# A change to a kernel

A Trainium2 kernel in raw Bass. Each change is traced through the code before it is run; then its result is given, and at the end why.

## The inputs

From the reference program:

~~~python
D_MODEL = 1024
BATCH = 1
SEQ = 128
DEPTH = 1
DEC_BATCH = 1
DEC_SEQ = 256
PAST_LEN = 128
GRID_W = 64
D_SSM = 512
SSM_GROUP = 16
N_SSM_GROUPS = D_SSM // SSM_GROUP
SSM_STATE = 64
N_DIR = 2
D_GMLP = D_MODEL - D_SSM
GMLP_HEADS = 4
GMLP_HEAD_DIM = D_GMLP // GMLP_HEADS
CHUNK = 128
D_MIX = D_SSM + D_GMLP
D_IN = D_SSM + 2 * D_GMLP
N_EXPERTS = 16
N_EXPERT_GROUPS = 4
EXPERTS_PER_GROUP = N_EXPERTS // N_EXPERT_GROUPS
TOP_K = 2
D_EXPERT = 512
N_MOD = 6
EPS = 1e-6
DT_MIN = 1e-3
DT_MAX = 1e-1
kernel_name = "hybrid_s5_gmlp_grouped_moe_diffusion_step"
~~~

The reference program's inputs, by name, type and shape:

~~~text
x_prompt: float32 [1, 128, 1024]
x_sample: float32 [1, 256, 1024]
c: float32 [1, 1024]
state_ssm_re: float32 [1, 1, 2, 32, 64]
state_ssm_im: float32 [1, 1, 2, 32, 64]
c_ctx: float32 [1024]
norm1_w: float32 [1, 1024]
norm2_w: float32 [1, 1024]
w_mod: float32 [1, 1024, 6144]
b_mod: float32 [1, 6144]
w_in: float32 [1, 1024, 1536]
ssm_a_re: float32 [1, 2, 32, 64]
ssm_a_im: float32 [1, 2, 32, 64]
ssm_log_dt: float32 [1, 2, 32]
ssm_b_re: float32 [1, 2, 32, 64, 16]
ssm_b_im: float32 [1, 2, 32, 64, 16]
ssm_c_re: float32 [1, 2, 32, 16, 64]
ssm_c_im: float32 [1, 2, 32, 16, 64]
ssm_d: float32 [1, 512]
w_glu: float32 [1, 512, 512]
gmlp_ln_w: float32 [1, 512]
gmlp_ln_b: float32 [1, 512]
gmlp_w_s: float32 [1, 4, 128, 128]
gmlp_b_s: float32 [1, 4, 128]
w_out: float32 [1, 1024, 1024]
router_w: float32 [1024, 16]
router_b: float32 [16]
w_gate: float32 [1, 16, 1024, 512]
w_up: float32 [1, 16, 1024, 512]
w_down: float32 [1, 16, 512, 1024]
final_norm_w: float32 [1024]
~~~

## The kernel

This version passes the check below. Parts that the changes do not touch are left out, as marked.

~~~python
from contextlib import ExitStack
import concourse.bass as bass
from concourse import mybir
F32 = mybir.dt.float32
I32 = mybir.dt.int32
U32 = mybir.dt.uint32
ALU = mybir.AluOpType
ACT = mybir.ActivationFunctionType
AX = mybir.AxisListType
P = 128
D = 1024
KD = D // P
DS = 512
NT = 3
# ... lines 15 to 23 left out
NE = 16
DE = 512
PAIRS = 2 * NT * P
HALF = 64
# ... lines 28 to 30 left out
PASSES = 6
# ... lines 32 to 37 left out
class Steps:
# ... lines 39 to 44 left out
    def settle(self, n=None):
        self.eng.wait_ge(self.sem, self.n if n is None else n)
def build(nc, io):
    ctx = ExitStack()
    with ctx:
        sems = {}
        def S(name):
            if name not in sems:
                sems[name] = ctx.enter_context(nc.semaphore(name))
            return sems[name]
# ... lines 55 to 61 left out
        wts = ctx.enter_context(nc.sbuf_tensor("wts", [P, 8], F32))
        src_u = ctx.enter_context(nc.sbuf_tensor("src_u", [P, 8], U32))
        psum = ctx.enter_context(nc.psum_tensor("psum", [P, 8, 512], F32))
        bank = [psum[:, i, :] for i in range(8)]
        def view(off, *dims):
            n = 1
            for x in dims:
                n *= x
            v = arena[:, off:off + n]
            if len(dims) == 2:
                v = v.rearrange("p (a b) -> p a b", a=dims[0])
            if len(dims) == 3:
                v = v.rearrange("p (a b c) -> p a b c", a=dims[0], b=dims[1])
            if len(dims) == 4:
                v = v.rearrange("p (a b c d) -> p a b c d", a=dims[0], b=dims[1], c=dims[2])
            return v
        def slot(s):
            return s * UNIT
        F = 9 * UNIT
        X = view(F, NT, D)
# ... lines 82 to 100 left out
        made = [view(slot(6) + 512 * i, Q, 16) for i in range(4)]
        prod1 = view(F + 10800, Q, 16)
        prod2 = view(F + 11312, Q, 16)
        Bt = view(slot(7), 2, Q, P)
        V = view(slot(5), 2, 32, ROWS)
        turned_re = view(F + 9776, 2, GP, 32)
        turned_im = view(F + 10800, 2, GP, 32)
        def row_pair(f, b):
            step = 32 * ROWS + b - f
            return arena[:, slot(5) + f:slot(5) + f + 2 * step].rearrange("p (d s) -> p d s", d=2)[
                :, :, 0:31 * ROWS + 1:ROWS].rearrange("p d (i g) -> p d i g", i=2)
        prm = slot(6) + 2176
# ... lines 113 to 115 left out
        wsraw = view(slot(2), HEADS, P)
        wsT = view(slot(2) + 512, HEADS, P)
        wout = [view(slot(7), KD, 512), view(slot(8), KD, 512)]
        g1rows = view(F + 6176, 2, D)
        abrows = view(F + 9776, 2, 2, D)
        mrow1 = arena[0:2, slot(8):slot(8) + 2048]
# ... lines 122 to 128 stand in the diff
        hTs = view(F + 3072, KD, READ)
        xs = view(F + 10752, 2, KD, HALF)
        first_rows = view(F + 12544, 512)
        hiddenT = view(F + 11776, 256)
        sg = view(F + 12032, 256)
# ... lines 134 to 145 stand in the diff
            return view(slot(b), 2, KD, DE), view(slot(b + 2), 4, D)
        cur = [F + 14928]
        def small(*dims):
            n = 1
            for x in dims:
                n *= x
            v = view(cur[0], *dims)
            cur[0] += n
            assert cur[0] <= F + 16128
            return v
        ident = small(P)
        vecT = small(P)
# ... lines 158 to 163 stand in the diff
        Tim = small(2, 2, GP)
        dt1, dt2 = small(2, 2, GP), small(2, 2, GP)
        pt1, pt2 = small(2, 2, GP), small(2, 2, GP)
        st = small(32)
# ... lines 168 to 173 left out
        def temp(*dims):
# ... lines 175 to 179 left out
            assert pc[0] <= slot(7)
# ... lines 181 to 198 left out
        modd = nc.dram_tensor("modulation_rows", (6, 2, D), F32, kind="Internal").ap()
# ... lines 200 to 234 left out
        tri = rtemp(P)
        ones = rtemp(P)
        desc = rtemp(NE)
        sig, sel, r1, r2 = (rtemp(NT, NE) for _ in range(4))
        above, equal = (view(F + 14080 + 192 * i, 12, 4, 4) for i in range(2))
        chosen_row = view(F + 14464, NT * NE + NE + 1)
        mk = view(F + 14464, NT, NE)
        before = view(F + 14544, 3 * NE + 1)
# ... lines 243 to 245 left out
        g1, g2, g3, g4 = (rtemp(NT, 4) for _ in range(4))
# ... lines 247 to 253 left out
        sgm = view(slot(6), 4, TOK)
        xtmp = view(F + 6176 + 2048, 512)
        def turn(p, e):
            return e * PASSES + p
# ... lines 258 to 263 stand in the diff
            def prologue_unit(i):
                n = 2 if i < 4 else KD
                sp.dma_start(view(slot(place[i]), n, UNIT // n), units[i][2]).then_inc(unit_sem(i)[0], 16)
            for i in range(2):
                sp.dma_start(dtr[32 * i:32 * i + 32, 0:2],
                             io["ssm_log_dt"][0].rearrange("d (g t) -> (d g) t", t=2)).then_inc(S("dt_in"), 16)
            for i, name in enumerate(("ssm_b_re", "ssm_b_im")):
                sp.dma_start(rawB[32 * i:32 * i + 32, :],
                             io[name][0].rearrange("d (g t) n h -> (d g) (t n h)", t=2)).then_inc(S("b_in"), 16)
            prologue_unit(0)
            prologue_unit(1)
            for i, name in enumerate(("ssm_c_re", "ssm_c_im")):
                sp.dma_start(rawC[32 * i:32 * i + 32, :],
                             io[name][0].rearrange("d (g t) h n -> (d g) (t h n)", t=2)).then_inc(S("c_in"), 16)
# ... lines 278 to 289 left out
            sp.dma_start(lnw, io["gmlp_ln_w"][0].partition_broadcast(P)).then_inc(S("ln_in"), 16)
            sp.dma_start(lnb, io["gmlp_ln_b"][0].partition_broadcast(P)).then_inc(S("ln_in"), 16)
            sp.dma_start(bsr, io["gmlp_b_s"][0].partition_broadcast(P)).then_inc(S("ln_in"), 16)
            sp.wait_ge(S("lk_ready"), 1)
            sp.dma_start(wsraw, io["gmlp_w_s"][0].rearrange("h p q -> p h q")).then_inc(S("ws_in"), 16)
# ... lines 295 to 301 left out
            sp.dma_start(wglu, io["w_glu"][0].rearrange("(k p) n -> p k n", p=P)).then_inc(S("wglu_in"), 16)
# ... lines 303 to 309 left out
            def load_down(j, e):
                sp.dma_start(expert_weights(j)[1].unsqueeze(1), wd[:, bass.ds(e, 1), :, :]).then_inc(S(f"dn_in{j}"), 16)
            def expert_at(place):
                return sp.value_load(exp_i[0:1, place:place + 1], min_val=0, max_val=NE - 1)
            def reload(j, place):
                e = expert_at(place)
                sp.wait_ge(S("gated"), (place - 2) * PASSES)
                load_gate_up(j, e)
                sp.wait_ge(S("downed"), (place - 2) * PASSES + 1)
# ... lines 319 to 332 left out
            sp.wait_ge(S("onehots_done"), 1)
# ... lines 334 to 336 left out
            sp.dma_start(expert_weights(2)[0][:, 0:1], wg[:, bass.ds(third, 1), :, :]).then_inc(S("gu_in2"), 16)
            sp.wait_ge(S("hs_ready"), 12)
            sp.dma_start(expert_weights(2)[0][:, 1:2], wu[:, bass.ds(third, 1), :, :]).then_inc(S("gu_in2"), 16)
# ... lines 340 to 352 stand in the diff
                sp.dma_start(dst, statesT[32 * ri:32 * ri + 32, :]).then_inc(S("out_done"), 16)
            for t in range(NT):
                sp.wait_ge(S("final_done"), t + 1)
                dst = io["out_p"][0] if t == 0 else io["out_s"][0, (t - 1) * P:t * P, :]
                sp.dma_start(dst, X[:, t, :]).then_inc(S("out_done"), 16)
            sp.wait_ge(S("out_done"), 16 * 5)
        @block.tensor
        def _(pe):
            mm, tr = nc.tensor.matmul, nc.tensor.transpose
            pe.wait_ge(S("ident_ready"), 1)
            pe.wait_ge(S("a_in"), 2 * 16)
            tr(bank[6][:, 0:64], arow[0:64, :], ident[0:64, 0:64])
            pe.wait_ge(S("adt_done"), 1)
            tr(bank[6][:, 128:192], adrow[0:64, :], ident[0:64, 0:64]).then_inc(S("acol_ready"), 1)
            pe.wait_ge(S("cond_in"), 2 * 16)
            tr(bank[7][:, 0:16], vrows[0:16, :], ident[0:16, 0:16]).then_inc(S("cond_ready"), 1)
            pe.wait_ge(S("b_in"), 32)
            for h in range(16):
                last = tr(bank[h // 8][:, (h % 8) * 64:(h % 8) * 64 + 64],
                          rawB.rearrange("q (n h) -> q h n", h=16)[:, h, :], ident[0:64, 0:64])
# ... lines 373 to 414 left out
            tr(bank[5][:, 96:160], srow[0:64, :], ident[0:64, 0:64]).then_inc(S("vec_ready"), 1)
# ... lines 416 to 455 left out
            for n in range(16):
                if n >= 4:
                    pe.wait_ge(S("v_copied_a") if n % 2 == 0 else S("v_copied_v"), n // 2 - 1)
                for ri in range(2):
                    for j in range(2):
                        q = 2 * n + j
                        c = (2 * ri + j) * NC
                        for g in range(2):
                            half = slice(HALF * g, HALF * g + HALF)
# ... lines 465 to 569 left out
            tr(bank[3][0:64, 0:P], fin.rearrange("p a b -> p (a b)"), ident[:, :]).then_inc(S("states_ready"), 1)
# ... lines 571 to 599 left out
            mm(bank[3][:, NE:NT * NE + NE + 1], ones[:, :], before, start=False, stop=True).then_inc(S("ranks_ready"), 1)
# ... lines 601 to 611 left out
            def gate_up(j, at, fresh, side=0):
                gu = expert_weights(j)[0]
                pe.wait_ge(S("x_staged"), at + 1)
# ... lines 615 to 620 left out
                last.then_inc(S("gated"), 1)
            def down(j, fresh, turned, evacuated):
                dn = expert_weights(j)[1]
                pe.wait_ge(S(f"dn_in{j}"), fresh * 16)
                pe.wait_ge(S("evacuated"), evacuated + 1)
# ... lines 626 to 633 left out
                last.then_inc(S("downed"), 1)
            def transposes(at):
                pe.wait_ge(S("multiplied"), at + 1)
# ... lines 637 to 639 left out
            def skipped(e, done):
                pe.wait_ge(S("gated"), turn(done, e))
                pe.wait_ge(S("crossed"), turn(done, e))
                pe.wait_ge(S("downed"), turn(done, e))
                pe.sem_inc(S("gated"), PASSES - done)
                pe.sem_inc(S("crossed"), PASSES - done)
                pe.sem_inc(S("downed"), PASSES - done)
            def expert_rest(j, e, use):
                n = pe.value_load(n_i[0:1, bass.ds(e, 1)], min_val=0, max_val=NT * P)
                with pe.If(n > HALF):
                    gate_up(j, turn(1, e), None, 1)
                    down(j, use + 1, turn(1, e), turn(0, e))
                    transposes(turn(1, e))
                    with pe.If(n > P):
                        gate_up(j, turn(2, e), None)
                        down(j, use + 1, turn(2, e), turn(1, e))
                        transposes(turn(2, e))
                        with pe.If(n > P + HALF):
                            with pe.Fori(3, PASSES) as q:
                                gate_up(j, q + turn(0, e), None)
                                down(j, use + 1, q + turn(0, e), q + turn(0, e) + -1)
                                transposes(q + turn(0, e))
                        with pe.Else():
                            skipped(e, 3)
                    with pe.Else():
                        skipped(e, 2)
                with pe.Else():
                    skipped(e, 1)
            pe.sem_inc(S("downed"), 1)
            pe.wait_ge(S("placed"), 1)
            for t in range(NT):
                for b in range(2):
                    for h in range(2):
                        k = 4 * h + 2 * b
                        last = mm(bank[2 + 3 * b][HALF * h:HALF * h + HALF, 0:256], places[:, t, :],
# ... lines 675 to 677 left out
            pe.wait_ge(S("first_held"), 2)
            for kk in range(4):
                last = tr(bank[1 - kk // 2][:, kk % 2 * P:kk % 2 * P + P], first_rows[:, kk * P:kk * P + P], ident[:, :])
            last.then_inc(S("first_sorted"), 1)
# ... lines 682 to 692 stand in the diff
                sorted_columns(t)
            pe.wait_ge(S("int_done"), 1)
            pe.wait_ge(S("hs_copied_a"), 6)
            pe.wait_ge(S("hs_copied_v"), 6)
            with pe.Fori(0, 5) as i:
                for j in range(SETS):
                    e = i * SETS + j
                    expert_rest(j, e, i)
# ... lines 701 to 716 stand in the diff
            A = nc.scalar.activation
            a = Steps(act, S("act_own"))
            for i, name in enumerate(("ssm_a_re", "ssm_a_im")):
                act.dma_start(arow[32 * i:32 * i + 32, :],
                              io[name][0].rearrange("d (g t) n -> (d g) (t n)", t=2)).then_inc(S("a_in"), 16)
            for r0, src in ((0, io["c_ctx"].rearrange("(k p) -> k p", p=P)),
                            (8, io["c"][0].rearrange("(k p) -> k p", p=P))):
                act.dma_start(vrows[r0:r0 + 8, :], src).then_inc(S("cond_in"), 16)
            for t in range(NT):
                src = io["x_prompt"][0] if t == 0 else io["x_sample"][0, (t - 1) * P:t * P, :]
                act.dma_start(X[:, t, :], src).then_inc(S("x_in"), 16)
            for r0, src in ((16, io["norm1_w"][0].rearrange("(k p) -> k p", p=P)),
                            (24, io["norm2_w"][0].rearrange("(k p) -> k p", p=P)),
                            (32, io["b_mod"][0].rearrange("(k p) -> k p", p=P))):
# ... lines 731 to 743 left out
            A(st[:, 3:6], st[:, 0:3], ACT.Sqrt, bias=epsc[:, 0:1], scale=1.0 / D).then_inc(S("root_done"), 1)
            act.wait_ge(S("rstd_done"), 1)
            for t in range(NT):
                A(xn[:, t, :], X[:, t, :], ACT.Copy, scale=st[:, 6 + t:7 + t]).then_inc(S("xn_done"), 1)
# ... lines 748 to 768 left out
            for k in range(KD):
# ... lines 770 to 774 left out
                A(h1T[:, k, T0[1]:TOK], b[:, T0[1]:TOK], ACT.Identity, bias=modT[:, 0, 1, k:k + 1],
                  scale=aff1[:, 1, k:k + 1]).then_inc(S("h1_done"), 1)
# ... lines 777 to 779 left out
            for n in range(0, 16, 2):
# ... lines 781 to 786 left out
                A(Bt[:, ri, q:q + 4, :], bank[4 + n % 4][:, :].rearrange("p (a b) -> p a b", a=4),
                  ACT.Copy).then_inc(S("bt_copied_a"), 1)
# ... lines 789 to 792 left out
            act.dma_start(modd[5][:, 0:512], mrow5).then_inc(S("modd_in5"), 16)
# ... lines 794 to 818 left out
            def row_half(i):
# ... lines 820 to 826 left out
                if i == 6:
                    act.wait_ge(S("mrow_done"), 7)
                    act.dma_start(modd[m][:, 512:D], mrow[:, c:c + 512]).then_inc(S("modd_in5"), 16)
                elif i % 2 == 1:
                    act.wait_ge(S("mrow_done"), i + 1)
                    act.dma_start(modd[m], mrow[:, c - 512:c + 512]).then_inc(S(f"modd_in{m}"), 16)
# ... lines 833 to 845 left out
            A(wsT.rearrange("p a b -> p (a b)"), bank[4][:, :], ACT.Copy).then_inc(S("ws_copied"), 1)
# ... lines 847 to 857 left out
            act.dma_start(g1rows.rearrange("p a b -> p (a b)"),
                          modd[2].rearrange("s d -> (s d)").partition_broadcast(P)).then_inc(S("g1_in"), 16)
# ... lines 860 to 865 left out
            for i, m in enumerate((4, 3)):
                act.wait_ge(S(f"modd_in{m}"), 16)
                act.dma_start(abrows[:, i].rearrange("p a b -> p (a b)"),
                              modd[m].rearrange("s d -> (s d)").partition_broadcast(P)).then_inc(S("ab_in"), 16)
                if i == 0:
                    act.dma_start(n2rows, io["norm2_w"][0].partition_broadcast(P)).then_inc(S("ab_in"), 16)
            A(warm[:, 1:2], epsc[:, :], ACT.Sqrt)
            def square(t):
# ... lines 874 to 876 left out
                A(st[:, 3 + t:4 + t], st[:, t:t + 1], ACT.Sqrt, bias=epsc[:, 0:1],
                  scale=1.0 / D).then_inc(S("root2_done"), 1)
            def h2_copy(n):
# ... lines 880 to 883 left out
                A(h2T[:, 4 * h:4 * h + 4, t * P:(t + 1) * P],
                  bank[(2, 4, 2)[t] + h][:, :].rearrange("p (a b) -> p a b", a=4),
                  ACT.Copy).then_inc(S("h2t_copied"), 1)
# ... lines 887 to 895 left out
            A(r1.rearrange("p a b -> p (a b)"), bank[7][:, 0:NT * NE], ACT.Exp, scale=-1.0).then_inc(S("exp_done"), 1)
            A(warm[:, 0:1], epsc[:, :], ACT.Silu)
            act.wait_ge(S("first_ready"), 1)
            A(first_rows[:, 0:256], bank[2][:, 0:256], ACT.Copy).then_inc(S("first_held"), 1)
            act.wait_ge(S("first_sorted"), 1)
            A(xs[:, 0].rearrange("p (h k) j -> p h k j", h=2)[:, :, 0:2, :],
              bank[1][:, 0:256].rearrange("p (k h j) -> p h k j", k=2, h=2), ACT.Copy).then_inc(S("first_staged"), 1)
            def gate(at):
                act.wait_ge(S("gated"), at + 1)
                A(sg[:, :], bank[0][:, 0:256], ACT.Silu).then_inc(S("silued"), 1)
            def sorted_copy(t):
                act.wait_ge(S("hs_ready"), 2 * t + 1)
                A(hTs[:, 0:4, t * P:(t + 1) * P], bank[SORT_BANK[t][0]][:, :].rearrange("p (a b) -> p a b", a=4),
# ... lines 909 to 919 stand in the diff
            act.sem_inc(S("evacuated"), 1)
            act.sem_inc(S("written"), 32)
            act.wait_ge(S("pad_sent"), 48)
            def evacuate(y, downed, before, row):
                act.wait_ge(S("downed"), downed + 1)
                A(ystage[:, y, :], bank[4][:, :], ACT.Copy).then_inc(S("evacuated"), 1)
                act.wait_ge(S("evacuated"), before + 2)
                act.wait_ge(S("written"), before * 32 + 32)
                for h in range(2):
                    act.dma_start(ysd[bass.ds(row, HALF), h * 512:h * 512 + 512],
                                  ystage[HALF * h:HALF * h + HALF, y, :]).then_inc(S("written"), 16)
            def skipped(e, done):
                act.wait_ge(S("silued"), turn(done, e))
                act.wait_ge(S("evacuated"), turn(done, e))
                act.sem_inc(S("silued"), PASSES - done)
                act.sem_inc(S("evacuated"), PASSES - done)
                act.sem_inc(S("written"), 32 * (PASSES - done))
            def expert_rest(e, y):
                n = act.value_load(n_i[0:1, bass.ds(e, 1)], min_val=0, max_val=NT * P)
                A(warm[:, 0:1], epsc[:, :], ACT.Silu)
                with act.If(n > HALF):
                    start = act.value_load(off_i[0:1, bass.ds(e, 1)], min_val=0, max_val=PAIRS - HALF)
                    gate(turn(1, e))
                    evacuate(2, turn(1, e), turn(0, e), start)
                    with act.If(n > P):
                        s1 = act.value_load(off_i[0:1, bass.ds(e, 1)], min_val=0, max_val=PAIRS - P)
                        gate(turn(2, e))
                        evacuate(1 - y, turn(2, e), turn(1, e), s1 + HALF)
                        with act.If(n > P + HALF):
                            s2 = act.value_load(off_i[0:1, bass.ds(e, 1)], min_val=0, max_val=PAIRS - P - HALF)
                            for q in range(3, PASSES):
                                gate(turn(q, e))
                                act.wait_ge(S("written"), turn(q - 1, e) * 32 + 32)
                                evacuate(2, turn(q, e), turn(q - 1, e), s2 + (q - 1) * HALF)
                        with act.Else():
                            skipped(e, 3)
                    with act.Else():
                        skipped(e, 2)
                with act.Else():
                    skipped(e, 1)
# ... lines 960 to 990 stand in the diff
            n = act.value_load(n_i[0:1, LAST:LAST + 1], min_val=0, max_val=NT * P)
# ... lines 992 to 997 stand in the diff
                    gate(turn(2, LAST))
                    hold(1)
                    with act.If(n > P + HALF):
                        s1 = act.value_load(off_i[0:1, LAST:LAST + 1], min_val=0, max_val=PAIRS - P - HALF)
                        for q in range(3, PASSES):
                            send(q - 2, s1 + (q - 2) * HALF)
                            gate(turn(q, LAST))
                            hold(q - 1)
                    with act.Else():
                        act.wait_ge(S("silued"), turn(3, LAST))
# ... lines 1008 to 1037 stand in the diff
                a(A(picked[:, t, 0, :], X[:, t, :], ACT.Square, accum_out=st[:, t:t + 1]))
                a.settle()
                A(st[:, 3 + t:4 + t], st[:, t:t + 1], ACT.Sqrt, bias=epsc[:, 0:1],
                  scale=1.0 / D).then_inc(S("root3_done"), 1)
        @block.vector
        def _(dve):
            V_ = nc.vector
            d = Steps(dve, S("dve_own"))
            def v(ins):
                d(ins)
                d.settle()
            tt, ts, stt, cp = V_.tensor_tensor, V_.tensor_scalar, V_.scalar_tensor_tensor, V_.tensor_copy
# ... lines 1050 to 1052 left out
            tt(adrow[0:64, :].rearrange("q (t n) -> q t n", t=2), arow[0:64, :].rearrange("q (t n) -> q t n", t=2),
               dtr[0:64, 0:2].unsqueeze(2).broadcast_to([64, 2, 64]), ALU.mult).then_inc(S("adt_done"), 1)
# ... lines 1055 to 1057 left out
            dve.sem_inc(S("acol_copied"), 1)
# ... lines 1059 to 1068 left out
            ts(sincos_in, sincos_in, lim, -lim, ALU.min, ALU.max).then_inc(S("phase_done"), 1)
# ... lines 1070 to 1161 left out
            for re, im, power in ((Tre, Tim, pw[:, 4]), (T2re, T2im, pw8)):
                one, other = (power[:, i, :].rearrange("p (d g) -> p d g", d=2) for i in range(2))
# ... lines 1164 to 1181 left out
            dve.sem_inc(S("params_done"), 1)
# ... lines 1183 to 1196 left out
            dve.sem_inc(S("v_init"), 1)
# ... lines 1198 to 1247 left out
            def add_out(n):
# ... lines 1249 to 1254 left out
                tt(X[:, t, c], X[:, t, c], xtmp[:, :], ALU.add).then_inc(S("x1_done"), 1)
# ... lines 1256 to 1273 left out
            flat = "p a b -> p (a b)"
# ... lines 1275 to 1305 left out
            stt(mk.rearrange("p t (g e) -> p (t g) e", e=4), beaten, 1.5,
                g3.rearrange(flat).unsqueeze(2).broadcast_to([P, 12, 4]), ALU.is_lt, ALU.mult).then_inc(S("mk_done"), 1)
# ... lines 1308 to 1310 left out
            tt(before[:, 2 * NE + 1:3 * NE + 1], before[:, NE:2 * NE], mk[:, 2, :], ALU.add).then_inc(S("before_done"), 1)
# ... lines 1312 to 1333 left out
            cp(pos_u[:, 0:6], g1.rearrange(flat)[:, 0:6]).then_inc(S("routed"), 1)
# ... lines 1335 to 1343 left out
            off, cnt, place = sel[:, 1, :], row[:, 1:NE + 1], r2[:, 0, :]
# ... lines 1345 to 1362 left out
            def multiply(at):
                dve.wait_ge(S("silued"), at + 1)
# ... lines 1365 to 1368 left out
            def skipped(e, done):
# ... lines 1370 to 1372 left out
                dve.sem_inc(S("x_staged"), PASSES - max(done, 2))
                dve.sem_inc(S("multiplied"), PASSES - done)
                dve.sem_inc(S("turned"), PASSES - done)
            def expert_rest(e):
                n = dve.value_load(n_i[0:1, bass.ds(e, 1)], min_val=0, max_val=NT * P)
                with dve.If(n > HALF):
                    turn_over(turn(1, e))
                    multiply(turn(1, e))
                    with dve.If(n > P):
                        s1 = dve.value_load(off_i[0:1, bass.ds(e, 1)], min_val=0, max_val=PAIRS - P)
                        stage_x(s1 + P)
                        turn_over(turn(2, e))
                        multiply(turn(2, e))
                        with dve.If(n > P + HALF):
                            s2 = dve.value_load(off_i[0:1, bass.ds(e, 1)], min_val=0, max_val=PAIRS - P - HALF)
                            for q in range(3, PASSES):
                                stage_x(s2 + q * HALF)
                                turn_over(turn(q, e))
                                multiply(turn(q, e))
                        with dve.Else():
                            skipped(e, 3)
                    with dve.Else():
                        skipped(e, 2)
                with dve.Else():
                    skipped(e, 1)
            dve.sem_inc(S("turned"), 1)
# ... lines 1399 to 1403 left out
            d(ts(r2[:, 0, :], cnt, float(HALF), None, ALU.is_gt))
            d(ts(r2[:, 1, :], cnt, float(P), None, ALU.is_gt))
            v(ts(r2[:, 2, :], cnt, float(P + HALF), 3.0, ALU.is_gt, ALU.mult))
            v(tt(r2[:, 0, :], r2[:, 0, :], r2[:, 1, :], ALU.add))
            v(tt(r2[:, 0, :], r2[:, 0, :], r2[:, 2, :], ALU.add))
            v(stt(r2[:, 1, :], r2[:, 0, :], float(HALF), off, ALU.mult, ALU.add))
            v(cp(last_i[:, :], r2[:, 1, :]))
            dve.sem_inc(S("int_done"), 1)
            v(tt(picks, chosen, sig.unsqueeze(1).broadcast_to([P, 2, NT, NE]), ALU.mult))
            v(V_.tensor_reduce(g2.rearrange(flat)[:, 0:6], picks.rearrange("p k t e -> p (k t) e"), AX.X, ALU.add))
            pair = g2.rearrange(flat)
            v(tt(q3[:, 0:NT], pair[:, 0:3], pair[:, 3:6], ALU.add))
# ... lines 1416 to 1444 stand in the diff
            dve.wait_ge(S("hs_copied_a"), 1)
            dve.wait_ge(S("hs_copied_v"), 1)
            stage_x(HALF, 1)
            def to_next(e):
                nxt = dve.value_load(off_i[0:1, bass.ds(e + 1, 1)], min_val=0, max_val=PAIRS)
                stage_x(nxt)
                turn_over(turn(PASSES, e))
# ... lines 1452 to 1455 left out
            dve.wait_ge(S("hs_copied_a"), 6)
            dve.wait_ge(S("hs_copied_v"), 6)
            dve.wait_ge(S("pad_done"), 1)
# ... lines 1459 to 1464 stand in the diff
                y0, y1 = picked[:, t, 0, :], picked[:, t, 1, :]
                stt(y0, y1, wts[:, 3 + t:4 + t], y0, ALU.mult, ALU.add).then_inc(S("join_step"), 1)
                dve.wait_ge(S("join_step"), n + 1)
                tt(y0, y0, g2rows[:, min(t, 1), :], ALU.mult).then_inc(S("join_step"), 1)
                dve.wait_ge(S("join_step"), n + 2)
                tt(X[:, t, :], X[:, t, :], y0, ALU.add).then_inc(S("join_step"), 1)
            def skip_last(done):
# ... lines 1472 to 1474 left out
                dve.sem_inc(S("x_staged"), PASSES - max(done, 2))
                dve.sem_inc(S("multiplied"), PASSES - done)
                dve.sem_inc(S("turned"), PASSES - done)
            n = dve.value_load(n_i[0:1, LAST:LAST + 1], min_val=0, max_val=NT * P)
            with dve.If(n > HALF):
                turn_over(turn(1, LAST))
                with dve.If(n > P):
                    s1 = dve.value_load(off_i[0:1, LAST:LAST + 1], min_val=0, max_val=PAIRS - P)
# ... lines 1483 to 1486 left out
                    with dve.If(n > P + HALF):
                        s2 = dve.value_load(off_i[0:1, LAST:LAST + 1], min_val=0, max_val=PAIRS - P - HALF)
                        for q in range(3, PASSES):
                            stage_x(s2 + q * HALF)
                            turn_over(turn(q, LAST))
                            multiply(turn(q, LAST))
# ... lines 1493 to 1527 stand in the diff
            for t in range(NT):
                dve.wait_ge(S("root3_done"), t + 1)
                v(V_.reciprocal(st[:, 6 + t:7 + t], st[:, 3 + t:4 + t]))
                stt(X[:, t, :], X[:, t, :], st[:, 6 + t:7 + t], fnw[:, :], ALU.mult,
                    ALU.mult).then_inc(S("final_done"), 1)
        @block.gpsimd
        def _(pool):
            G = nc.gpsimd
            p = Steps(pool, S("pool_own"))
            def w(ins):
                p(ins)
                p.settle()
            w(G.memset(ident[:, :], 0.0))
            G.affine_select(out=ident[:, :], in_=ident[:, :], compare_op=ALU.not_equal, fill=1.0, base=0,
                            pattern=[[-1, P]], channel_multiplier=1).then_inc(S("ident_ready"), 1)
            for i, name in enumerate(("state_ssm_re", "state_ssm_im")):
                pool.dma_start(srow[32 * i:32 * i + 32, :],
                               io[name][0, 0].rearrange("d (g t) n -> (d g) (t n)", t=2)).then_inc(S("d_in"), 16)
            for t in range(CH):
                pool.dma_start(vrows[80:96, 32 * t:32 * t + 32],
                               io["ssm_d"][0].rearrange("(g h) -> g h", h=32)).then_inc(S("d_in"), 16)
            w(G.memset(side[:, :], 0.0))
            for g in range(2):
                part = slice(64 * g, 64 * g + 64)
                p(G.memset(side[part, g:g + 1], 1.0))
                w(G.memset(side[part, 2 + g:3 + g], -1.0))
            G.memset(h1T[:, :, P:T0[1]], 0.0).then_inc(S("gap_done"), 1)
# ... lines 1555 to 1567 left out
            pool.sem_inc(S("diag_done"), 1)
# ... lines 1569 to 1580 left out
            pool.dma_start(router_w, io["router_w"].rearrange("(k p) n -> p k n", p=P)).then_inc(S("rw_in"), 16)
            pool.dma_start(rbrow, io["router_b"].partition_broadcast(P)).then_inc(S("rw_in"), 16)
# ... lines 1583 to 1587 left out
            G.tensor_copy(desc[:, :], desc_i).then_inc(S("tri_done"), 1)
            pool.wait_ge(S("rw_in"), 32)
            pool.wait_ge(S("ab_in"), 48)
            w(G.tensor_scalar(abrows[:, 0], abrows[:, 0], 1.0, None, ALU.add))
            G.tensor_tensor(abrows[:, 0], abrows[:, 0], n2rows[:, :].unsqueeze(1).broadcast_to([P, 2, D]),
                            ALU.mult).then_inc(S("a2_done"), 1)
            pool.wait_ge(S("a2_done"), 1)
            w(G.memset(earlier[:, :, :], 1.0))
            G.affine_select(out=earlier[:, :, :], in_=earlier[:, :, :], compare_op=ALU.is_gt, fill=0.0, base=0,
                            pattern=[[1, 4], [-1, 4]], channel_multiplier=0).then_inc(S("tri_done"), 1)
            w(G.iota(count_i, [[1, HALF]], base=0, channel_multiplier=0))
            pool.wait_ge(S("a2_done"), 1)
            G.tensor_copy(count_row, count_i).then_inc(S("tri_done"), 1)
            pool.wait_ge(S("h2_done"), 1)
            for i in range(3):
                pool.dma_start(ysd[PAIRS + (i - 1) * P:PAIRS + i * P, :], h2[:, 0, :]).then_inc(S("pad_sent"), 16)
            pool.wait_ge(S("routed"), 1)
            for k in range(2):
                for t in range(NT):
                    pool.indirect_dma_start(
# ... lines 1608 to 1626 stand in the diff
            "w_gate", "w_up", "w_down", "final_norm_w"]
OUTS = [("out_p", (1, 128, 1024)), ("out_s", (1, 256, 1024)), ("out_re", (1, 1, 2, 32, 64)),
        ("out_im", (1, 1, 2, 32, 64))]
def kernel(**inputs):
# ... lines 1631 to 1634 left out
    arrays, io = {}, {}
    for name in IN_NAMES:
        a = np.ascontiguousarray(inputs[name])
        arrays[f"in_{name}"] = a
        io[name] = nc.dram_tensor(f"in_{name}", a.shape, mybir.dt.from_np(a.dtype), kind="ExternalInput").ap()
    for name, shape in OUTS:
        io[name] = nc.dram_tensor(name, shape, F32, kind="ExternalOutput").ap()
    build(nc, io)
    r = run_bass_kernel_spmd(nc, [arrays], core_ids=[0])
    return tuple(r.results[0][name] for name, _ in OUTS)
~~~

## The check

Each version is built for the chip and then run in the instruction-level simulator with its race detector on. The run must end, and the outputs must be finite and agree with the reference within bounds. A version can fail by a data race, a semaphore race, a deadlock, NaN or inf, wrong values, a read of memory that it has not written, or a refusal by the build. The simulator fills memory that was never written with NaN and refuses most reads of bytes that still belong to an earlier tile.

## Change 1, to the kernel above

~~~diff
--- before.py
+++ after.py
@@ -122,7 +122,7 @@
         n2rows = view(F + 13872, D)
         mrow = arena[0:2, slot(2) + 1024:slot(2) + 4096]
         mrow5 = arena[0:2, F + 14384:F + 14896]
-        g2rows = view(slot(0), 2, D)
+        g2rows = view(slot(0) + 6144, 2, D)
         h2 = view(slot(6), NT, D)
         h2T = view(F + 3072, KD, NT * P)
         hsr = view(slot(7), 6, D)
@@ -134,12 +134,11 @@
         hidden = view(F + 12288, 256)
         places = view(F + 12288, NT, HALF)
         ystage = view(F + 12544, 3, 512)
-        picked = view(slot(6), NT, 2, D)
-        fnw = view(slot(1), D)
-        g2halves = view(slot(1) + 1024, 2, 512)
-        late_y = view(slot(2), 2, 2, 512)
-        onehots = view(slot(8) + 2048, 2, NT, P)
-        late_T = view(F + 14080, 2, NT, P)
+        picked = view(slot(0), NT, 2, D)
+        fnw = view(slot(2), D)
+        g2halves = view(slot(2) + 1024, 2, 512)
+        late_y = view(slot(6), 3, 2, 512)
+        late_T = view(slot(2) + 2048, 3, NT, P)
         count_row = view(F + 14848, HALF)
         def expert_weights(j):
             b = (3, 0, 6)[j]
@@ -158,6 +157,7 @@
         sil = small(KD, 2)
         modT = small(2, 2, KD)
         aff1 = small(2, KD)
+        onehots = [view(F + 14080 + 384 * i, NT, P) for i in range(2)] + [view(cur[0], NT, P)]
         Tre = small(2, 2, GP)
         T2re = small(2, 2, GP)
         T2im = small(2, 2, GP)
@@ -258,6 +258,7 @@
         def late_bank(t):
             return psum[:, (1, 5, 0)[t]:(4, 7, 8)[t]:(2, 1, 7)[t], :]
         LAST = NE - 1
+        PREV = NE - 2
         block = ctx.enter_context(nc.Block())
         @block.sync
         def _(sp):
@@ -340,13 +341,6 @@
             load_down(2, third)
             for e in range(SETS, NE):
                 reload(e % SETS, e)
-            sp.wait_ge(S("downed"), 14 * PASSES + 1)
-            sp.dma_start(g2rows.rearrange("p a b -> p (a b)"),
-                         modd[5].rearrange("s d -> (s d)").partition_broadcast(P)).then_inc(S("g2_in"), 16)
-            for h in range(2):
-                sp.dma_start(g2halves[HALF * h:HALF * h + HALF],
-                             modd[5][:, h * 512:h * 512 + 512].partition_broadcast(HALF)).then_inc(S("g2_in"), 16)
-            sp.dma_start(fnw, io["final_norm_w"].partition_broadcast(P)).then_inc(S("fnw_in"), 16)
             sp.wait_ge(S("states_copied"), 1)
             for ri, name in enumerate(("out_re", "out_im")):
                 dst = io[name].rearrange("a b d (g t) n -> (a b d g) (t n)", t=2)
@@ -682,11 +676,6 @@
             pe.wait_ge(S("first_staged"), 1)
             gate_up(0, 0, 1)
             sorted_columns(0)
-            pe.wait_ge(S("onehots_done"), 1)
-            for i in range(2 * NT):
-                last = tr(bank[1 + 2 * (i // 4)][:, (i % 4) * P:(i % 4) * P + P], onehots[:, i // NT, i % NT, :],
-                          ident[:, :])
-            last.then_inc(S("late_ready"), 1)
             transposes(0)
             pe.wait_ge(S("late_copied"), 2)
             for t in range(1, 6):
@@ -701,16 +690,27 @@
                     gate_up((j + 1) % SETS, turn(0, e + 1), i + (j + 1) // SETS + 1)
                     down(j, i + 1, turn(PASSES, e), turn(PASSES - 1, e))
                     transposes(turn(0, e + 1))
+            def late_part(part, t, h):
+                half = slice(HALF * h, HALF * h + HALF)
+                return mm(late_bank(t)[:, h, :], late_T[half, part, t, :], late_y[half, part, min(t, 1), :],
+                          start=(part == 0), stop=(part == 2))
+            pe.wait_ge(S("onehots_done"), 1)
+            for i in range(3 * NT):
+                last = tr(bank[(1, 3, 7)[i // 4]][:, (i % 4) * P:(i % 4) * P + P],
+                          onehots[i // NT][:, i % NT, :], ident[:, :])
+            last.then_inc(S("late_ready"), 1)
             expert_rest(0, LAST, 5)
             down(0, 6, turn(PASSES, LAST), turn(PASSES - 1, LAST))
-            pe.wait_ge(S("late_copied"), 2)
-            for t in range(NT):
-                for part, ready in ((0, "held_scaled"), (1, "last_scaled")):
-                    pe.wait_ge(S(ready), min(t, 1) + 1)
+            pe.wait_ge(S("late_copied"), 3)
+            for part in range(2):
+                for t in range(NT):
+                    pe.wait_ge(S("held_scaled"), 2 * part + min(t, 1) + 1)
                     for h in range(2):
-                        half = slice(HALF * h, HALF * h + HALF)
-                        last = mm(late_bank(t)[:, h, :], late_T[half, part, t, :],
-                                  late_y[half, part, min(t, 1), :], start=(part == 0), stop=(part == 1))
+                        late_part(part, t, h)
+            for t in range(NT):
+                pe.wait_ge(S("last_scaled"), min(t, 1) + 1)
+                for h in range(2):
+                    last = late_part(2, t, h)
                 last.then_inc(S("late_added"), 1)
         @block.scalar
         def _(act):
@@ -909,11 +909,6 @@
                   ACT.Copy).then_inc(S("hs_copied_a"), 1)
             gate(0)
             sorted_copy(0)
-            act.wait_ge(S("late_ready"), 1)
-            for i in range(2):
-                n = 4 - 2 * i
-                A(late_T.rearrange("p a t c -> p (a t c)")[:, 512 * i:512 * i + n * P], bank[1 + 2 * i][:, 0:n * P],
-                  ACT.Copy).then_inc(S("late_copied"), 1)
             for t in range(1, 6):
                 sorted_copy(t)
             act.wait_ge(S("int_done"), 1)
@@ -960,31 +955,49 @@
             def last_pass(e, y):
                 end = act.value_load(last_i[0:1, bass.ds(e, 1)], min_val=0, max_val=SORTED - HALF)
                 evacuate(y, turn(PASSES, e), turn(PASSES - 1, e), end)
-            with act.Fori(0, 7) as i:
+            with act.Fori(0, 6) as i:
                 for y in range(2):
-                    e = i * 2 + y
-                    expert_rest(e, y)
-                    gate(turn(0, e + 1))
-                    last_pass(e, y)
-            expert_rest(NE - 2, 0)
-            last_pass(NE - 2, 0)
-            gate(turn(0, LAST))
-            def weigh(t, k):
+                    expert_rest(i * 2 + y, y)
+                    gate(turn(0, i * 2 + y + 1))
+                    last_pass(i * 2 + y, y)
+            expert_rest(PREV - 2, 0)
+            gate(turn(0, PREV - 1))
+            last_pass(PREV - 2, 0)
+            expert_rest(PREV - 1, 1)
+            gate(turn(0, PREV))
+            act.wait_ge(S("gated"), turn(0, PREV))
+            act.dma_start(g2rows.rearrange("p a b -> p (a b)"),
+                          modd[5].rearrange("s d -> (s d)").partition_broadcast(P)).then_inc(S("g2_in"), 16)
+            last_pass(PREV - 1, 1)
+            for h in range(2):
+                act.dma_start(g2halves[HALF * h:HALF * h + HALF],
+                              modd[5][:, h * 512:h * 512 + 512].partition_broadcast(HALF)).then_inc(S("g2_in"), 16)
+            act.dma_start(fnw, io["final_norm_w"].partition_broadcast(P)).then_inc(S("fnw_in"), 16)
+            expert_rest(PREV, 0)
+            def gate_last():
+                gate(turn(0, LAST))
+                act.wait_ge(S("downed"), turn(PASSES, PREV) + 1)
+                A(ystage[:, 0, :], bank[4][:, :], ACT.Copy).then_inc(S("evacuated"), 1)
+                act.wait_ge(S("late_ready"), 1)
+                for i in range(3):
+                    n = (4, 4, 1)[i]
+                    A(late_T.rearrange("p a t c -> p (a t c)")[:, 512 * i:512 * i + n * P],
+                      bank[(1, 3, 7)[i]][:, 0:n * P], ACT.Copy).then_inc(S("late_copied"), 1)
+            def weigh(t):
                 act.wait_ge(S(f"picked_in{t}"), 32)
-                A(picked[:, t, k, :], picked[:, t, k, :], ACT.Copy,
-                  scale=wts[:, 3 * k + t:3 * k + t + 1]).then_inc(S("weighed"), 1)
+                A(picked[:, t, 0, :], picked[:, t, 0, :], ACT.Copy, scale=wts[:, t:t + 1]).then_inc(S("weighed"), 1)
             def hold(q):
                 act.wait_ge(S("downed"), turn(q, LAST) + 2)
                 if q == 0:
-                    act.wait_ge(S("written"), 32 * (turn(0, LAST) + 1))
+                    act.wait_ge(S("written"), 32 * turn(PASSES, PREV))
                 else:
                     act.wait_ge(S("late_written"), 32 * q)
-                A(ystage[:, 0, :], bank[4][:, :], ACT.Copy).then_inc(S("evacuated"), 1)
+                A(ystage[:, 1, :], bank[4][:, :], ACT.Copy).then_inc(S("evacuated"), 1)
             def send(q, row):
                 act.wait_ge(S("evacuated"), turn(q, LAST) + 2)
                 for h in range(2):
                     act.dma_start(ysd[bass.ds(row, HALF), h * 512:h * 512 + 512],
-                                  ystage[HALF * h:HALF * h + HALF, 0, :]).then_inc(S("late_written"), 16)
+                                  ystage[HALF * h:HALF * h + HALF, 1, :]).then_inc(S("late_written"), 16)
             def skip_last(done):
                 act.sem_inc(S("silued"), PASSES - done)
                 act.sem_inc(S("evacuated"), PASSES - done)
@@ -992,6 +1005,7 @@
             with act.If(n > HALF):
                 with act.If(n > P):
                     s0 = act.value_load(off_i[0:1, LAST:LAST + 1], min_val=0, max_val=PAIRS - P)
+                    gate_last()
                     gate(turn(1, LAST))
                     hold(0)
                     send(0, s0)
@@ -1008,30 +1022,27 @@
                         act.wait_ge(S("evacuated"), turn(3, LAST))
                         skip_last(3)
                         act.sem_inc(S("late_written"), 32 * 3)
-                    weigh(0, 0)
-                    weigh(1, 0)
-                    weigh(2, 0)
-                    weigh(2, 1)
+                    for t in range(NT):
+                        weigh(t)
                 with act.Else():
                     act.sem_inc(S("late_written"), 32 * 4)
-                    weigh(0, 0)
-                    weigh(1, 0)
+                    gate_last()
+                    weigh(0)
+                    weigh(1)
                     gate(turn(1, LAST))
-                    weigh(2, 0)
-                    weigh(2, 1)
                     hold(0)
                     act.wait_ge(S("silued"), turn(2, LAST))
                     act.wait_ge(S("evacuated"), turn(2, LAST))
                     skip_last(2)
+                    weigh(2)
             with act.Else():
+                act.sem_inc(S("late_written"), 32 * 4)
+                gate_last()
                 act.wait_ge(S("silued"), turn(1, LAST))
                 act.wait_ge(S("evacuated"), turn(1, LAST))
                 skip_last(1)
-                act.sem_inc(S("late_written"), 32 * 4)
-                weigh(0, 0)
-                weigh(1, 0)
-                weigh(2, 0)
-                weigh(2, 1)
+                for t in range(NT):
+                    weigh(t)
             A(warm[:, 2:3], epsc[:, :], ACT.Sqrt)
             for t in range(NT):
                 act.wait_ge(S("x2_done"), t + 1)
@@ -1416,29 +1427,33 @@
             v(V_.reciprocal(st[:, 24:27], q3[:, 0:NT]))
             d(tt(wts[:, 0:3], pair[:, 0:3], st[:, 24:27], ALU.mult))
             v(tt(wts[:, 3:6], pair[:, 3:6], st[:, 24:27], ALU.mult))
-            pos, start, from_held = g1.rearrange(flat)[:, 0:6], r2[:, 1, LAST:LAST + 1], r2[:, 0, 0:1]
-            held_w, last_w, held_at = (g.rearrange(flat)[:, 0:6] for g in (g2, g3, g4))
-            last_at = sel[:, 2, 0:6]
-            v(stt(from_held, start, -float(HALF), off[:, LAST:LAST + 1], ALU.add, ALU.max))
-            d(ts(held_at, pos, from_held, None, ALU.subtract))
-            v(ts(held_w, pos, from_held, None, ALU.is_ge))
-            d(ts(last_w, pos, start, None, ALU.is_ge))
-            v(stt(mk[:, 0, 0:6], held_w, float(PAIRS), pos, ALU.mult, ALU.max))
+            pos, off_last = g1.rearrange(flat)[:, 0:6], off[:, LAST:LAST + 1]
+            start_prev, start_last, from_held = r2[:, 1, PREV:PREV + 1], r2[:, 1, LAST:LAST + 1], r2[:, 0, 0:1]
+            marks, held = r1.rearrange(flat), sig.rearrange(flat)
+            late = marks[:, 36:42]
+            v(stt(from_held, start_last, -float(HALF), off_last, ALU.add, ALU.max))
+            for i, bound in ((18, start_prev), (24, off_last), (30, from_held), (12, start_last)):
+                d(ts(marks[:, i:i + 6], pos, bound, None, ALU.is_ge))
+            d.settle()
+            d(tt(marks[:, 0:6], marks[:, 18:24], marks[:, 24:30], ALU.subtract))
+            v(tt(marks[:, 6:12], marks[:, 30:36], marks[:, 12:18], ALU.subtract))
+            v(tt(late, marks[:, 0:6], marks[:, 30:36], ALU.add))
+            d(tt(held[:, 0:18].rearrange("p (a b) -> p a b", a=3), marks[:, 0:18].rearrange("p (a b) -> p a b", a=3),
+                 wts[:, 0:6].unsqueeze(1).broadcast_to([P, 3, 6]), ALU.mult))
+            d(stt(mk[:, 0, 0:6], late, float(PAIRS), pos, ALU.mult, ALU.max))
+            for part, bound in enumerate((start_prev, from_held, start_last)):
+                d(ts(held[:, 18 + 6 * part:24 + 6 * part], pos, bound, None, ALU.subtract))
+            v(tt(marks[:, 18:24], late, wts[:, 0:6], ALU.mult))
             d(cp(src_u[:, 0:6], mk[:, 0, 0:6]))
-            d(tt(held_w, held_w, wts[:, 0:6], ALU.mult))
-            v(tt(last_w, last_w, wts[:, 0:6], ALU.mult))
-            d(ts(last_at, pos, start, None, ALU.subtract))
-            d(tt(wts[:, 0:6], wts[:, 0:6], held_w, ALU.subtract))
-            v(tt(held_w, held_w, last_w, ALU.subtract))
+            v(tt(wts[:, 0:6], wts[:, 0:6], marks[:, 18:24], ALU.subtract))
             dve.wait_ge(S("tri_done"), 3)
-            counts = count_row.unsqueeze(1).broadcast_to([P, 2, HALF])
-            for part, at, weight in ((0, held_at, held_w), (1, last_at, last_w)):
+            for part in range(3):
                 for t in range(NT):
-                    o = onehots[:, part, t, :].rearrange("p (h j) -> p h j", h=2)
-                    second = tri[:, :].rearrange("p (h j) -> p h j", h=2)
-                    d(ts(o, counts, at[:, t:t + 1], weight[:, t:t + 1], ALU.is_equal, ALU.mult))
-                    v(ts(second, counts, at[:, 3 + t:4 + t], weight[:, 3 + t:4 + t], ALU.is_equal, ALU.mult))
-                    v(tt(o, o, second, ALU.add))
+                    one, two, n = tri[:, 0:HALF], tri[:, HALF:P], 6 * part + t
+                    d(ts(one, count_row, held[:, 18 + n:19 + n], held[:, n:n + 1], ALU.is_equal, ALU.mult))
+                    v(ts(two, count_row, held[:, 21 + n:22 + n], held[:, n + 3:n + 4], ALU.is_equal, ALU.mult))
+                    one, two = (x.unsqueeze(1).broadcast_to([P, 2, HALF]) for x in (one, two))
+                    v(tt(onehots[part][:, t, :].rearrange("p (h j) -> p h j", h=2), one, two, ALU.add))
             dve.sem_inc(S("onehots_done"), 1)
             multiply(0)
             sorted_copy(0)
@@ -1459,6 +1474,11 @@
             with dve.Fori(0, NE - 1) as e:
                 expert_rest(e)
                 to_next(e)
+            def scale_prev():
+                dve.wait_ge(S("g2_in"), 48)
+                dve.wait_ge(S("evacuated"), turn(PASSES, PREV) + 1)
+                for g in range(2):
+                    tt(late_y[:, 0, g, :], ystage[:, 0, :], g2halves[:, g, :], ALU.mult).then_inc(S("held_scaled"), 1)
             def join(t):
                 n = 3 * t
                 dve.wait_ge(S("weighed"), t + 1)
@@ -1493,35 +1513,31 @@
                     with dve.Else():
                         skip_last(3)
                     turn_over(turn(PASSES, LAST))
-                    dve.wait_ge(S("g2_in"), 48)
+                    scale_prev()
                     join(0)
-                    join(1)
                 with dve.Else():
-                    dve.wait_ge(S("g2_in"), 48)
+                    scale_prev()
                     join(0)
                     multiply(turn(1, LAST))
-                    join(1)
                     skip_last(2)
                     turn_over(turn(PASSES, LAST))
             with dve.Else():
+                dve.wait_ge(S("g2_in"), 48)
+                join(0)
                 skip_last(1)
                 turn_over(turn(PASSES, LAST))
-                dve.wait_ge(S("g2_in"), 48)
-                join(0)
-                join(1)
-            dve.wait_ge(S("g2_in"), 48)
+                scale_prev()
             dve.wait_ge(S("evacuated"), turn(PASSES, LAST))
             for g in range(2):
-                tt(late_y[:, 0, g, :], ystage[:, 0, :], g2halves[:, g, :], ALU.mult).then_inc(S("held_scaled"), 1)
+                tt(late_y[:, 1, g, :], ystage[:, 1, :], g2halves[:, g, :], ALU.mult).then_inc(S("held_scaled"), 1)
+            join(1)
             dve.wait_ge(S("downed"), turn(PASSES, LAST) + 1)
             for g in range(2):
-                tt(late_y[:, 1, g, :], bank[4][:, :], g2halves[:, g, :], ALU.mult).then_inc(S("last_scaled"), 1)
+                tt(late_y[:, 2, g, :], bank[4][:, :], g2halves[:, g, :], ALU.mult).then_inc(S("last_scaled"), 1)
+            join(2)
             for t in range(NT):
                 dve.wait_ge(S("late_added"), t + 1)
-                if t < 2:
-                    dve.wait_ge(S("join_step"), 3 * t + 3)
-                else:
-                    dve.wait_ge(S("joined"), 1)
+                dve.wait_ge(S("join_step"), 3 * t + 3)
                 x2 = X[:, t, :].rearrange("p (h c) -> p h c", h=2)
                 tt(x2, x2, late_bank(t), ALU.add).then_inc(S("x2_done"), 1)
             dve.wait_ge(S("fnw_in"), 16)
@@ -1608,19 +1624,15 @@
                         out=hsd, out_offset=bass.IndirectOffsetOnAxis(ap=pos_u[:, 3 * k + t:3 * k + t + 1], axis=0),
                         in_=h2[:, t, :], in_offset=None).then_inc(S("tok_sent"), 16)
             G.memset(hTs[:, :, PAIRS:READ], 0.0).then_inc(S("pad_done"), 1)
-            pool.wait_ge(S("written"), 32 * (turn(0, LAST) + 1))
+            pool.wait_ge(S("written"), 32 * turn(PASSES, PREV))
             pool.wait_ge(S("late_written"), 32 * 4)
+            pool.wait_ge(S("gated"), turn(0, PREV))
             for t in range(NT):
                 for k in range(2):
                     pool.indirect_dma_start(
                         out=picked[:, t, k, :], out_offset=None, in_=ysd,
                         in_offset=bass.IndirectOffsetOnAxis(ap=src_u[:, 3 * k + t:3 * k + t + 1], axis=0)
                     ).then_inc(S(f"picked_in{t}"), 16)
-            pool.wait_ge(S("weighed"), 4)
-            pool.wait_ge(S("g2_in"), 48)
-            w(G.tensor_tensor(picked[:, 2, 0, :], picked[:, 2, 0, :], picked[:, 2, 1, :], ALU.add))
-            w(G.tensor_tensor(picked[:, 2, 0, :], picked[:, 2, 0, :], g2rows[:, 1, :], ALU.mult))
-            G.tensor_tensor(X[:, 2, :], X[:, 2, :], picked[:, 2, 0, :], ALU.add).then_inc(S("joined"), 1)
 IN_NAMES = ["x_prompt", "x_sample", "c", "state_ssm_re", "state_ssm_im", "c_ctx", "norm1_w", "norm2_w", "w_mod",
             "b_mod", "w_in", "ssm_a_re", "ssm_a_im", "ssm_log_dt", "ssm_b_re", "ssm_b_im", "ssm_c_re", "ssm_c_im",
             "ssm_d", "w_glu", "gmlp_ln_w", "gmlp_ln_b", "gmlp_w_s", "gmlp_b_s", "w_out", "router_w", "router_b",
~~~

### Trace

1. The diff, hunk by hunk.
 - Views: `g2rows` goes to `slot(0) + 6144`, `picked` to `slot(0)`, `fnw`, `g2halves` and a three-part `late_T` to `slot(2)`, `late_y` (three parts) to `slot(6)`.
 - `onehots` becomes three views: two at F+14080 and F+14464, one at `cur[0]` over `Tre` and the names after it. `PREV` = 14.
 - Sync: the loads of `g2rows`, `g2halves` and `fnw` and their `downed` wait leave this queue.
 - Tensor, early: the `onehots_done` wait, six transposes and the `late_ready` increment go from between `sorted_columns(0)` and `transposes(0)`.
 - Tensor, late: nine transposes into banks 1, 3, 7 before `expert_rest(0, LAST, 5)`, then a `late_copied` wait of 3 and three-part sums.
 - Scalar, early: two copies incrementing `late_copied` go. Scalar, late: the loop is split, the DMAs arrive here, `gate_last` copies `late_T` three times, and `hold`/`send` use `ystage[:, 1]`.
 - Vector: new marks, held weights and onehots; `scale_prev`; `join` now covers all three t.
 - Pool: new waits before the gathers; the t = 2 join goes.

2. Space and lifetime of the moved views. `expert_weights` gives 2·8·512 = 8192 columns at slot b and 4096 at slot b+2, so a slot is 4096 columns. Expert 13 is in set 1 (slots 0, 1, 2), expert 14 in set 2 (6, 7, 8), expert 15 in set 0 (3, 4, 5).
 `picked` covers slot(0)+0 to 6144 and `g2rows` 6144 to 8192, all gate/up weights of expert 13. `fnw`, `g2halves` and `late_T` end at slot(2)+2048+1152 = 3200, below 4096.
 Does anything write them while expert 13 is still read? Scalar waits `act.wait_ge(S("gated"), turn(0, PREV))` = 84 before `g2rows`, and the pool waits for the same 84 before the gathers. Gate-up of expert 14 comes after every gate-up of 13 on the tensor queue, whose matmuls the Trainium skill says complete in program order. This closes.
 `g2halves` follows `last_pass(PREV - 1, 1)`, whose `downed` wait is 84+1 = 85, the last down of expert 13. It closes as well.

3. `ystage` slots. Part 0 must survive from `gate_last` to `scale_prev`. Expert 13 with y = 1 uses slots 2 and 0 in its rest and 1 at its end; expert 14 uses 2 and 1. The final evacuation of 13 is turn 84, and it waits `written` ≥ 32·83+32 = 32·84, so every send through turn 83 (the slot 0 send of turn 80 included) has landed. The copy into `ystage[:, 0, :]` is safe.
 `hold(0)` waits 32·turn(6, 14) = 32·90. The initial 32 plus turns 1 to 89 gives 32·90, since turn 90 is no longer sent. The count agrees.
 `late_written` reaches 128 on each branch: four sends; one send plus 32·3; or 32·4 added directly.

4. The marks. Part 0 is `pos >= start_prev` minus `pos >= off_last`. With at most 192 rows for expert 14, `start_prev` is at most `off_last`, since the start advances by 0, 64 or 128 columns. With 193 to 320 rows it advances by 320, beyond `off_last`, and the difference becomes −1 for some positions. Does the input reach that? It needs more than half of 384 tokens on one expert; the mean is 48. This cannot be settled from the lines printed.
 Late positions read row 768 (`PAIRS`), written by the `pad_sent` DMAs, and their weight in `wts` becomes 0. That closes.

5. The vector temporaries. `r1` and `sig` hold 48 columns each; marks use up to 42 and held up to 36. `mk[:, 0, 0:6]` is at F+14464, which onehots part 1 overwrites, but `cp(src_u...)` is settled by the following `v` first. `count_row` at F+14848 starts where part 1 ends. No fault here.

6. The early tensor section, now that the block has gone. The first trips on the tensor queue read, after the diff:
 `gate_up(0, 0, 1)`, `sorted_columns(0)`, `transposes(0)`, `pe.wait_ge(S("late_copied"), 2)`, then `for t in range(1, 6):`.
 The wait on `late_copied` is an unchanged line of the hunk. Its former purpose was to keep `sorted_columns(1..5)` off bank 3 until scalar had copied the onehot transposes. Which increments can meet it now?
 The two that did were the removed lines in scalar between `sorted_copy(0)` and `for t in range(1, 6)`. The remaining one printed is in `gate_last`: `.then_inc(S("late_copied"), 1)`, three times.

7. Can `gate_last` run before the tensor engine passes the wait? On scalar the order is `gate(0)`, `sorted_copy(0)`, `sorted_copy(1)` and so on, then the Fori loop, and only then `gate_last`. `sorted_copy(1)` waits `act.wait_ge(S("hs_ready"), 2 * t + 1)` = 3, which needs tensor's `sorted_columns(1)`, after the wait in question.
 Even beyond that, `gate_last` begins with `gate(turn(0, LAST))`, `gated` ≥ 91, and later waits `late_ready`, which the tensor engine increments after its whole Fori loop. Both lie behind the same wait on the tensor queue.
 So tensor waits for `late_copied` ≥ 2 at value 0, and scalar waits for tensor. This is a cycle.

8. Could an omitted line supply the increments? Before the change the two scalar increments exactly met both waits of 2, and the new late wait is 3, equal to the three copies in `gate_last`. An unseen additional increment would have left those counts loose. Nothing printed offers one.

9. Remaining places. The late transposes use banks 1, 3, 7 beside live expert passes; the bank of `transposes` is in left-out lines, so that stays open. The nine transposes fill 4, 4 and 1 blocks of 128 columns, and scalar copies the same 4, 4, 1. `late_added`, `last_scaled` and `held_scaled` counts agree (2·part + min(t,1) + 1 is at most 4, from two groups of two). These all lie behind the stop of step 7.

10. Weighing. The retained `late_copied` wait of 2 before `sorted_columns(1)` has lost both its early increments, and the replacing ones depend on the waiting engine's later work. That is certain on every schedule and independent of the data. It comes before any late bank use, and the −1 mark of step 4 would only matter at the end. No operand in the diff looks illegal to the build. The forecast is that the run stops with tensor and scalar waiting on each other, while vector, sync and pool wait behind them.

Verdict before the run: it deadlocks (chance of passing: 3 in 100).

### Result

The version deadlocked.

~~~text
DeadlockException: Deadlock detected!
simulate(): machine quiescent with 15 timeline(s) still parked — deadlock:
  Core 0: PE waits for ACT, ACT waits for PE.
  The program has branches, so an instruction said to be still to come may never run.
  Core 0: PE is stuck at I-1672 (EventSemaphore, just before kernel.py:602): late_copied (Sem211) is 0 and must be >= 2. ACT I-3893 (Activation,
~~~

## Trying a fix

Steps 6 and 7 found this. The first part of the message is PE at `late_copied` (Sem211) 0, needing 2: the wait kept before `sorted_columns(1)`. The ACT part is cut off. The three increments left belong to the late wait of 3, so the early wait must go.

~~~diff
--- before.py
+++ after.py
@@ -678,5 +678,4 @@
             sorted_columns(0)
             transposes(0)
-            pe.wait_ge(S("late_copied"), 2)
             for t in range(1, 6):
                 sorted_columns(t)
~~~

No early onehot transpose is left in banks 1 and 3, so nothing there needs the removed wait, and the late wait of 3 still matches its copies. The old wait also ordered `sorted_columns(1)` after scalar's `sorted_copy(0)`; left-out lines may have leaned on that. The `modd[5]` loads moved to scalar, and the late banks could hide a second fault. The printed counts agree, so a pass is likely. Chance of passing: 83 in 100.

The patched version passed the check.

The pass confirms that the leftover wait caused the deadlock and that no second fault showed on this input; the patched version was not run on a chip. The patch cures the fault: it takes out one stale wait and gives up no part of the change. The try's worry that left-out lines might lean on the order after `sorted_copy(0)` was a guess, and the check reported no such race.

## Why change 1 failed

The deciding rule is in the code: a wait needs an increment that does not depend on passing it, and each engine takes its own queue in program order. In the kernel before the change, the two early scalar copies stood between `sorted_copy(0)` and `sorted_copy(1)` and met this wait.

A chip would hang too: the Trainium skill's debugging page names unsatisfiable semaphore waits as a usual cause of hangs (not run).

The trace in hindsight. Steps 6 and 7 decided it.

Step 4 has a wrong bound: "With 193 to 320 rows it advances by 320, beyond `off_last`". At 320 rows the start equals `off_last`; the difference can be −1 only from 193 to 319. The patched version does not touch the marks; the passing run does not show that this case was reached.

The value 0 in the message settles step 8's doubt about an omitted increment. Step 6's purpose for bank 3 was a guess, `SORT_BANK` being left out. Step 5's "No fault here" covers neither the third `onehots` view at `cur[0]` nor its neighbours, with `GP` left out. Step 2 does not check `late_y`. The passing run reported no fault from these views or from the bank use that step 9 left open.

To carry over. When a change moves or deletes instructions that increment a semaphore, list every wait on that semaphore and check that each count can still be reached by increments that do not depend on passing that wait.
